# A change to a kernel

A Trainium2 kernel in Tile for eight cores. Each change is traced through the code before it is run; then its result is given, and at the end why.

## The inputs

From the reference program:

~~~python
D_MODEL = 4096
BATCH = 1
SEQ = 256
DEPTH = 1
MEM_LEN = 256
HEAD_DIM = 128
DIL_GROUPS = ((128, 1), (512, 4), (2048, 16))
ATTN_WIDTH = 3 * D_MODEL // 8
CONV_WIDTH = 3 * D_MODEL // 8
XATTN_WIDTH = D_MODEL // 4
MIX_WIDTH = ATTN_WIDTH + CONV_WIDTH + XATTN_WIDTH
N_ATTN_HEADS = ATTN_WIDTH // HEAD_DIM
HEADS_PER_DIL = N_ATTN_HEADS // len(DIL_GROUPS)
N_XATTN_HEADS = 4
XATTN_HEAD_DIM = XATTN_WIDTH // N_XATTN_HEADS
CONV_K = 3
IN_COLS = 4 * ATTN_WIDTH + 4 * CONV_WIDTH + 2 * XATTN_WIDTH
BLOCK = 128
ROPE_THETA = 10000.0
EPS = 1e-6
NEG_INF = -1e30
kernel_name = "hybrid_dilated_conv_memory_layer"
_drawn_inputs = setup_float32
def setup_float32(seed: int = 0) -> dict:
    key = jax.random.key(0)
    ks = jax.random.split(key, 10)
    f32 = jnp.float32
    x = jax.random.normal(ks[0], (BATCH, SEQ, D_MODEL), f32)
    mem = jax.random.normal(ks[1], (BATCH, MEM_LEN, D_MODEL), f32)
    pre_norm = 1.0 + 0.05 * jax.random.normal(ks[2], (DEPTH, D_MODEL), f32)
    w_in = jax.random.normal(ks[3], (DEPTH, D_MODEL, IN_COLS), f32) * D_MODEL ** -0.5
    conv_w = jax.random.normal(ks[4], (DEPTH, CONV_K, CONV_WIDTH), f32) * CONV_K ** -0.5
    mem_norm = 1.0 + 0.05 * jax.random.normal(ks[5], (DEPTH, D_MODEL), f32)
    w_mem_kv = jax.random.normal(ks[6], (DEPTH, D_MODEL, 2 * XATTN_WIDTH), f32) * D_MODEL ** -0.5
    w_out = jax.random.normal(ks[7], (DEPTH, MIX_WIDTH, D_MODEL), f32) * MIX_WIDTH ** -0.5
    post_norm = 1.0 + 0.05 * jax.random.normal(ks[8], (DEPTH, D_MODEL), f32)
    return {"x": x, "mem": mem, "pre_norm": pre_norm, "w_in": w_in, "conv_w": conv_w,
            "mem_norm": mem_norm, "w_mem_kv": w_mem_kv, "w_out": w_out,
            "post_norm": post_norm}
def setup_float32(seed=0):
    import zlib
    import numpy as np
    out = dict(_drawn_inputs(seed))
    spreads = {}
    factors = {'mem_norm': 8.0}
    for name, (base, spread) in spreads.items():
        noise = np.random.default_rng([zlib.crc32(name.encode()), seed]).standard_normal(out[name].shape)
        drawn = base * np.exp(spread * noise) if base else spread * noise
        out[name] = __import__('jax').numpy.asarray(drawn.astype(out[name].dtype))
    for name, factor in factors.items():
        out[name] = (out[name] * factor).astype(out[name].dtype)
    return out
def setup_inputs():
    return {k: jnp.asarray(v).astype(jnp.bfloat16) for k, v in setup_float32(0).items()}
~~~

## The kernel

This version passes the check below. Parts that the changes do not touch are left out, as marked.

~~~python
from contextlib import ExitStack
import ml_dtypes
import numpy as np
import concourse.bass as bass
from concourse import mybir
from concourse.libnrt import (
    PhysicalAddress,
    get_dma_mask_from_physical,
    logical_to_physical_core_id,
)
BF = mybir.dt.bfloat16
F32 = mybir.dt.float32
F16 = mybir.dt.float16
ALU = mybir.AluOpType
ACTF = mybir.ActivationFunctionType
AX = mybir.AxisListType
POOL = mybir.EngineType.Pool
EPS = 1e-6
D = 4096
S = 256
DEPTH_A = 5
DEPTH_B = 4
DEPTH_C = 3
KT = 32
def input_shard_spec():
    chip = ("core_a", "core_b", "hbm")
    return {
        "w_out": (None, None, chip),
        "post_norm": (None, chip),
        "mem": (None, None, chip),
        "mem_norm": (None, chip),
        "w_mem_kv": (None, chip, None),
    }
def _rope_tables():
    def cs(half, pos):
        inv = 1.0 / (10000.0 ** (np.arange(half, dtype=np.float64) / half))
        ang = inv[:, None] * np.asarray(pos, np.float64)[None, :]
        return np.cos(ang), np.sin(ang)
# ... lines 39 to 44 left out
    one, zero = np.ones((128, S)), np.zeros((128, S))
# ... lines 46 to 52 left out
def _masks():
    out = np.zeros((2, 128, 3, S), np.float32)
    j = np.arange(S)[None, :]
    for h in range(2):
        i = np.arange(128)[:, None] + 128 * h
        for g, dil in enumerate((1, 4, 16)):
            d = i - j
            ok = (d >= 0) & (d % dil == 0) & (d // dil <= 128)
            out[h, :, g, :] = np.where(ok, 0.0, -1e30)
    return out.reshape(2, 128, 3 * S)
def _arm_targets(arm, n=4):
    node = arm.node_id_4
    r = arm.logical % 8
    chip = arm.logical - r
    got = {}
    for q in range(n):
        ph = logical_to_physical_core_id(chip + r - r % n + q, node, trn_type="TRN2")
        got[q] = (
            PhysicalAddress.from_phys(ph),
            get_dma_mask_from_physical(int(arm) % 128, ph),
        )
    return r, got
def _split_engines(masks, counts):
    taken, got = 0, []
    for mask, n in zip(masks, counts):
        free = [e for e in range(16) if mask >> e & 1 and not taken >> e & 1][:n]
        assert len(free) == n, (masks, counts)
        m = sum(1 << e for e in free)
        taken |= m
        got.append(m)
    return got
def kernel(tc, ins, outs):
# ... lines 85 to 91 left out
    pre = ins["pre_norm"]
# ... lines 93 to 99 left out
    identf_d = nc.inline_tensor(ident_np, name="ident_f")
    ident_d = nc.inline_tensor(ident_np.astype(ml_dtypes.bfloat16), name="ident_b")
    sel_np = np.zeros((2, 128, 2), np.float32)
    sel_np[0, :, 0] = 1.0
    sel_np[1, :, 0] = 0.5
    sel_np[1, :, 1] = 0.5
    sel_d = nc.inline_tensor(sel_np, name="sel_tab")
    def core_idx(eng):
        pid = eng.partition_id()
        return eng.snap(pid // 2), eng.snap(pid // 4), eng.snap(pid % 4), eng.snap(pid % 2)
    with ExitStack() as es:
        consts = es.enter_context(tc.sbuf_pool(name="consts", bufs=1))
        wpool = es.enter_context(tc.sbuf_pool(name="wts", bufs=10))
        big = es.enter_context(tc.sbuf_pool(name="big", bufs=1))
        work = es.enter_context(tc.sbuf_pool(name="work", bufs=2))
        one = es.enter_context(tc.sbuf_pool(name="one", bufs=1))
        psum = es.enter_context(tc.psum_pool(name="ps", bufs=6))
        psum_t = es.enter_context(tc.psum_pool(name="pst", bufs=2))
        can1 = one.tile([128, 2816], BF, name="can1")
        can2 = one.tile([128, 2, 2, 2, 128], BF, name="can2")
        yAall = one.tile([128, 8, 5, 128], BF, name="yAall")
        can3 = one.tile([128, 2, 258], BF, name="can3")
        can4 = one.tile([128, 258], BF, name="can4")
        yTall = one.tile([128, 8, 2, 128], BF, name="yTall")
        yHall = one.tile([128, 8, 128], BF, name="yHall")
        mall = big.tile([128, 8, 516], BF, name="mall", tag="f0")
        mmsg = big.tile([128, 8, 516], BF, name="mmsg", tag="f1")
        ces = ExitStack()
        cc = ces.enter_context(
            tc.collective(
                replica_groups=groups,
                shared_outs=[t[:] for t in (can1, can2, can3, can4, yAall, yTall, yHall, mall)],
                sems=8,
            )
        )
        gam = consts.tile([32, 128], BF, name="gam")
        gmm = consts.tile([4, 128], BF, name="gmm")
        ident = consts.tile([128, 128], BF, name="ident")
        nc.scalar.dma_start(out=gmm[:], in_=memn[0].rearrange("(j p) -> j p", p=128))
        nc.scalar.dma_start(out=ident[:], in_=ident_d[:, :])
        nc.scalar.dma_start(out=gam[:], in_=pre[0].rearrange("(j p) -> j p", p=128))
        eps = consts.tile([128, 1], F32, name="eps")
        nc.gpsimd.memset(eps[:], EPS)
        j_s, s_s, m_s, h_s = core_idx(nc.sync)
        j_p, s_p, m_p, h_p = core_idx(nc.gpsimd)
        mhalf = consts.tile([128, 2], F32, name="mhalf")
        nc.gpsimd.memset(mhalf[:], -0.5)
        gcv = consts.tile([16, 128], BF, name="gcv")
        nc.vector.memset(gcv[:], 0.0)
        for t in range(3):
            nc.gpsimd.dma_start(
                out=gcv[5 * t : 5 * t + 3, :], in_=conv_w[:, bass.ds(j_p * 384 + t * 128, 128)]
            )
        sel = consts.tile([128, 2], F32, name="sel")
# ... lines 154 to 156 left out
        xn = [big.tile([128, D], BF, name="xn%d" % t) for t in range(2)]
        mn = one.tile([128, 2, 512], BF, name="mn", tag="mn")
        loads = []
        def load(dst, src, depth):
            ins_ = nc.sync.dma_start(out=dst, in_=src)
            if len(loads) >= 10:
                tc.add_manual_dep(
                    ins_.ins, loads[-depth].ins.name,
                    mybir.DependencyInfo(mybir.DependencyClass.Sync, mybir.DependencyReason.DATA),
                    reason="bounded queue",
                )
            loads.append(ins_)
        m_v = mem.rearrange("(t p) d -> p t d", p=128)
        wa = w_in[:, 0:6144].rearrange("(kt p) (m g s c) -> p kt m g s c", p=128, m=4, g=3, s=2)
        wx = w_in[:, 12288:14336].rearrange("(kt p) (q s b c) -> p kt q s b c", p=128, q=2, s=2, b=2)
        wm = w_mkv.rearrange("(kt p) c -> p kt c", p=128)
        wc = w_in[:, 6144:12288].rearrange("(kt p) (s c) -> p kt s c", p=128, s=4)
        wo = w_out.rearrange("(kt p) c -> p kt c", p=128)
        mq_s = nc.sync.snap(m_s // 2)
        identf = consts.tile([128, 128], F32, name="identf")
        tab = consts.tile([128, 6, S], F32, name="rope")
        tab16 = consts.tile([128, 6, S], F16, name="rope16")
        mask = consts.tile([128, 3 * S], BF, name="mask")
        gpost = consts.tile([128, 512], BF, name="gpost")
        def load_x(c):
            for t in range(2):
                load(
                    xn[t][:, c * 512 : (c + 1) * 512],
                    x[t * 128 : (t + 1) * 128, c * 512 : (c + 1) * 512],
                    DEPTH_A,
                )
        load(mn[:], m_v, DEPTH_A)
        w2 = []
        for c in range(2):
            w = wpool.tile([128, 4, 1024], BF, name="w")
            for e in range(4):
                load(
                    w[:, :, e * 256 : (e + 1) * 256],
                    wm[:, :, c * 1024 + e * 256 : c * 1024 + (e + 1) * 256], DEPTH_A)
            w2.append(w)
            if c == 0:
                load_x(0)
        w1 = []
        for c in range(8):
            w = wpool.tile([128, 4, 1024], BF, name="w")
            ks = slice(4 * c, 4 * c + 4)
            for g in range(3):
                load(
                    w[:, :, g * 256 : (g + 1) * 256],
                    wa[:, ks, bass.ds(m_s, 1), g, bass.ds(s_s, 1), :].rearrange(
                        "p k o i d -> p k (o i d)"
                    ), DEPTH_A)
                if g == (1 if c == 0 else 0) and c < 7:
                    load_x(c + 1)
            load(
                w[:, :, 768:1024],
                wx[
                    :, ks, bass.ds(mq_s, 1), bass.ds(s_s, 1), bass.ds(h_s, 1), :
                ].rearrange("p k o i b d -> p k (o i b d)"), DEPTH_A)
            w1.append(w)
            if c == 2:
                load(identf[:], identf_d[:, :], DEPTH_A)
                load(
                    tab16[:, 4:6],
                    rope_d[bass.ds(m_s, 1), 4:6].rearrange("o t p s -> p (o t) s"),
                    DEPTH_A,
                )
            if c == 5:
                load(
                    tab16[:, 0:4],
                    rope_d[bass.ds(m_s, 1), 0:4].rearrange("o t p s -> p (o t) s"),
# ... lines 228 to 233 left out
        while k0 < KT:
            n = min(5, KT - k0)
            w = wpool.tile([128, n, 2, 384], BF, name="w")
# ... lines 237 to 257 left out
        for pair in rows:
            w = wpool.tile([128, 8, 512], BF, name="w")
            for e in range(4):
                load(
                    w[:, 2 * e : 2 * e + 2],
                    pair[e // 2][:, 2 * (e % 2) : 2 * (e % 2) + 2, :],
                    DEPTH_C,
                )
            w5.append(w)
        wz = consts.tile([128, 256], BF, name="wz")
        nc.vector.memset(wz[:], 0.0)
        wps = psum_t.tile([128, 256], F32, name="tp")
        for n in range(17):
            nc.tensor.matmul(wps[:], lhsT=wz[:, 0:128], rhs=wz[:], start=True, stop=True)
        def per_partition(src, n, nm):
            ps = psum_t.tile([128, n], BF, name="tp")
            nc.tensor.transpose(ps[:], src[:], ident[0:n, 0:n])
            dst = consts.tile([128, n], F32, name=nm)
            nc.vector.tensor_copy(dst[:], ps[:])
            return dst
        gmT = per_partition(gmm, 4, "gmT")
        xT = big.tile([128, KT, S], BF, name="xT")
        def transpose_in(src, c0, dst, g, split=False):
            tp = psum_t.tile([128, 4, S], BF, name="tp")
            for k in range(4):
                for t in range(2):
                    col = c0 + k * 128
                    nc.tensor.transpose(
                        tp[:, k, t * 128 : (t + 1) * 128], src(t)[:, col : col + 128], ident[:]
                    )
            if split:
                for k in range(4):
                    nc.vector.tensor_scalar(
                        dst[:, k], tp[:, k], g[:, k : k + 1], None, op0=ALU.mult
                    )
                return
            nc.vector.tensor_tensor(
                out=dst, in0=tp[:], in1=g.unsqueeze(2).to_broadcast([128, 4, S]), op=ALU.mult
            )
        pe_order = ExitStack()
        pe_order.enter_context(tc.manual_schedule(engines={mybir.EngineType.PE, mybir.EngineType.Activation, mybir.EngineType.DVE}))
        def x_in(c):
            transpose_in(lambda t: xn[t], c * 512, xT[:, 4 * c : 4 * c + 4, :], gT[:, 4 * c : 4 * c + 4])
        def rstd(ss, nm):
            v = one.tile([128, 2], F32, name=nm + "v")
            nc.vector.tensor_scalar(v[:], ss[:], 1.0 / D, EPS, op0=ALU.mult, op1=ALU.add)
            nc.gpsimd.tensor_tensor(out=v[:], in0=v[:], in1=mhalf[:], op=ALU.pow)
            rb = one.tile([128, 2, 128], F32, name=nm + "rb", tag="rb")
            nc.vector.tensor_copy(rb[:], v[:].unsqueeze(2).to_broadcast([128, 2, 128]))
            return rb
        def on_all(rb, nm):
            bps = psum_t.tile([128, S], F32, name="tp")
            for t in range(2):
                nc.tensor.matmul(
                    bps[:, t * 128 : (t + 1) * 128], lhsT=rb[:, t], rhs=identf[:],
                    start=True, stop=True,
                )
            rbc = one.tile([128, S], F32, name=nm + "rbc")
            nc.vector.tensor_copy(rbc[:], bps[:])
            return rbc
        xsp = one.tile([128, 2, 8], F32, name="xsp")
        def x_sq(c):
            for t in range(2):
                junk = one.tile([128, 1024], BF, name="junk", tag="ctz")
                nc.scalar.activation(
                    junk[:, 0:512], xn[t][:, c * 512 : (c + 1) * 512], ACTF.Square,
                    accum_out=xsp[:, t, c : c + 1],
                )
        def th(ap):
            return ap.rearrange("p (t s) -> p t s", t=2)
        def rope_pair(a0, a1, cos, sin, outs_):
            for o, (p, q, op) in enumerate(((a0, a1, ALU.subtract), (a1, a0, ALU.add))):
                t1 = work.tile([128, 2, S], F32, name="t1")
                t2 = work.tile([128, 2, S], F32, name="t2")
                nc.vector.tensor_tensor(out=t1[:, 0], in0=p, in1=cos, op=ALU.mult)
                nc.vector.tensor_tensor(out=t2[:, 0], in0=q, in1=sin, op=ALU.mult)
                nc.vector.tensor_tensor(out=outs_[o], in0=th(t1[:, 0]), in1=th(t2[:, 0]), op=op)
        def group_exchange(dst_tile, moves, recv):
            for arm in tc.SwitchCoreId([POOL], n=256):
                r, tgt = _arm_targets(arm)
                lst = moves(r % 4)
                ms = _split_engines([tgt[q][1] for q, *_ in lst], [n for *_, n in lst])
                cc.remote_dma_fused(
                    [
                        bass.RemoteDMATransfer(
                            dma_engine_mask=m,
                            srcs=[s_],
                            dsts=[
                                bass.Dst(
                                    d_, rid=tgt[q][0].rid, pnc=tgt[q][0].pnc, write_sem=recv.sem
                                )
                            ],
                            alu_op=bass.HOSTGEN_ALU_COPY,
                        )
                        for (q, d_, s_, _), m in zip(lst, ms)
                    ]
                )
            cc.wait_inc(recv, 16, acquire=[dst_tile[:]])
        def f2(ap):
            return ap.rearrange("p a b -> p (a b)")
        def f3(ap):
            return ap.rearrange("p a b c -> p (a b c)")
        mT = one.tile([128, 4, S], BF, name="mT", tag="mR")
        transpose_in(lambda t: mn[:, t], 0, mT[:], gmT[:], True)
        for n in range(3):
            nc.tensor.matmul(wps[:], lhsT=wz[:, 0:128], rhs=wz[:], start=True, stop=True)
        gT = per_partition(gam, 32, "gT")
        for j in range(8):
            ps = psum.tile([128, 2, S], F32, name="acc")
# ... lines 367 to 381 left out
        ms = one.tile([128, 2], F32, name="ms")
        for t in range(2):
            junk = one.tile([128, 1024], BF, name="junk", tag="ctz")
            nc.scalar.activation(
                junk[:, 0:512], mn[:, t, :], ACTF.Square, accum_out=ms[:, t : t + 1]
            )
        msb = ms[:].unsqueeze(1).to_broadcast([128, 8, 2])
        nc.vector.tensor_copy(mmsg[:, :, 512:514], msb)
        nc.vector.tensor_tensor(
            out=mmsg[:, :, 514:516], in0=msb, in1=mmsg[:, :, 512:514], op=ALU.subtract
        )
        inc = cc.remote_dma_broadcast_einops(
            mall[:], mmsg[:], remote_sem=cc.sems[0], rearrange="R p S f -> S p R f"
        )
        cc.wait_inc(cc.sems[0], inc, acquire=[mall[:]])
        msum = one.tile([128, 2, S], F32, name="msum", tag="sc")
        mem_rows = {}
        def mem_sum(u):
            nc.vector.tensor_reduce(
                msum[:, u, :],
                mall[:, :, u * S : (u + 1) * S].rearrange("p r s -> p s r"),
                axis=AX.X,
                op=ALU.add,
            )
        def mem_rms():
            mss = one.tile([128, 2], F32, name="mss")
            nc.vector.tensor_reduce(
                mss[:],
                mall[:, :, 512:516].rearrange("p r (a t) -> p t r a", t=2),
                axis=AX.XY,
                op=ALU.add,
            )
            return rstd(mss, "m")
        def mem_tab(rb):
            rm = on_all(rb, "m")
            for q in range(4, 6):
                nc.gpsimd.tensor_tensor(out=tab[:, q, :], in0=tab16[:, q, :], in1=rm[:], op=ALU.mult)
        def mem_rope():
            mM = one.tile([128, 2, 2, 128], BF, name="mM", tag="mn")
            rope_pair(
                msum[:, 0, :], msum[:, 1, :], tab[:, 4, :], tab[:, 5, :],
                [mM[:, :, 0, :], mM[:, :, 1, :]],
            )
            def moves2(m):
                d_ = f3(can2[:, 1 - m // 2])
                return [(2 * (m % 2) + h, d_, f3(mM[:]), 8) for h in range(2)]
            group_exchange(can2, moves2, cc.sems[2])
        acc1 = [psum.tile([128, 2, S], F32, name="acc") for _ in range(4)]
        x_sq(0)
        for c in range(8):
            if 0 < c < 7:
                x_in(c + 1)
            if c < 7:
                x_sq(c + 1)
            if c == 3:
                rbm = mem_rms()
                mem_sum(0)
            if c == 4:
                mem_tab(rbm)
                mem_sum(1)
            if c == 5:
                mem_rope()
            if c == 6:
                xss = one.tile([128, 2], F32, name="xss")
                nc.vector.tensor_reduce(xss[:], xsp[:], axis=AX.X, op=ALU.add)
                rbx = rstd(xss, "x")
            if c == 7:
                rx = on_all(rbx, "x")
                for q in range(4):
                    nc.gpsimd.tensor_tensor(
                        out=tab[:, q, :], in0=tab16[:, q, :], in1=rx[:], op=ALU.mult
                    )
            steps = [(k, u) for k in range(4) for u in range(8)]
            if c in (0, 7):
                steps = [(k, 2 * v + e) for v in range(4) for k in range(4) for e in range(2)]
            for n_, (k, u) in enumerate(steps):
                if c == 0 and n_ == 8:
                    x_in(1)
                kk = 4 * c + k
                nc.tensor.matmul(
                    acc1[u // 2][:, u % 2, :],
                    lhsT=w1[c][:, k, u * 128 : (u + 1) * 128],
                    rhs=xT[:, kk, :],
                    start=(kk == 0 and u % 2 == 0),
                    stop=(kk == KT - 1),
                    skip_group_check=True,
                )
        fin = [big.tile([128, 8, 516], BF, name="fin%d" % t, tag="f%d" % t) for t in range(2)]
        for f in fin:
            nc.gpsimd.memset(f[:].bitcast(mybir.dt.uint32), 0)
        mR = one.tile([128, 2, 2, 3, 128], BF, name="mR", tag="mR")
        mX = one.tile([128, 2, 2, 128], BF, name="mX")
        def acc(u):
            return acc1[u // 2][:, u % 2, :]
        for g in range(3):
            t1 = work.tile([128, 2, S], F32, name="t1")
            t2 = work.tile([128, 2, S], F32, name="t2")
            def tb(q, lo, hi):
                return tab[lo:hi, q, :].unsqueeze(1).to_broadcast([hi - lo, 2, S])
# ... lines 481 to 496 left out
        def moves1(m):
            lst = []
            for q in range(4):
                a, h = divmod(q, 2)
                if m in (1, 2):
                    lst.append((q, cK if m == 1 else cV, f3(mR[:, a]), 3))
                else:
                    lst.append((q, cQ if m == 0 else cZ, f2(mR[:, a, h]), 3))
            for h in range(2):
                lst.append((2 * (m % 2) + h, cQX if m < 2 else cZX, f2(mX[:, h]), 2))
            return lst
        group_exchange(can1, moves1, cc.sems[1])
        yA = one.tile([128, 5, 128], BF, name="yA")
        def softmax(sc_ap, n, scale, nm):
            nmx = one.tile([128, 1], F32, name=nm + "nmx")
# ... lines 512 to 514 left out
            p = one.tile([128, n], BF, name=nm + "p")
            ssum = one.tile([128, 1], F32, name=nm + "sum")
# ... lines 517 to 519 left out
            rs = one.tile([128, 1], F32, name=nm + "rs")
            nc.vector.reciprocal(rs[:], ssum[:])
            dg = one.tile([128, 128], BF, name=nm + "dg", tag=nm + "dg")
# ... lines 523 to 525 left out
        def self_scores():
# ... lines 527 to 529 left out
            sc = one.tile([128, 3, S], F32, name="sc", tag="sc")
            sps0 = psum.tile([128, 2, S], F32, name="acc")
            sps1 = psum.tile([128, 2, S], F32, name="acc")
# ... lines 533 to 546 left out
            vps = psum_t.tile([128, 6, 128], BF, name="tp")
            for t in range(2):
                for g in range(3):
                    nc.tensor.transpose(vps[:, t * 3 + g, :], v4[:, t, g, :], ident[:])
            vt = one.tile([128, 6, 128], BF, name="vt")
            nc.vector.tensor_copy(vt[:], vps[:])
            att.update(p=p, dg=dg, vt=vt)
        def self_probs():
            p, dg = att["p"], att["dg"]
            pT = one.tile([128, 6, 128], BF, name="pT")
            for half in range(2):
                pps = psum.tile([128, 3, 128], F32, name="acc")
                for b in range(3):
                    blk = half * 3 + b
                    nc.tensor.matmul(
                        pps[:, b, :], lhsT=p[:, blk * 128 : (blk + 1) * 128], rhs=dg[:],
                        start=True, stop=True, skip_group_check=True,
                    )
                nc.scalar.copy(pT[:, half * 3 : half * 3 + 3, :], pps[:])
            zz = one.tile([128, 5, 128], F32, name="zz")
            zcat = can1[:, 1920:2304].rearrange("p (g s) -> p g s", g=3)
            nc.scalar.activation(zz[:, 0:3, :], zcat, ACTF.Tanh, scale=0.5)
            zxc = cZX.rearrange("p (g s) -> p g s", g=2)
            nc.scalar.activation(zz[:, 3:5, :], zxc, ACTF.Tanh, scale=0.5)
            nc.vector.scalar_tensor_tensor(
                out=zz[:, 0:3, :], in0=zz[:, 0:3, :], scalar=1.0, in1=zcat, op0=ALU.add, op1=ALU.mult
            )
            nc.vector.scalar_tensor_tensor(
                out=zz[:, 3:5, :], in0=zz[:, 3:5, :], scalar=1.0, in1=zxc, op0=ALU.add, op1=ALU.mult
            )
            att.update(pT=pT, zz=zz)
        def self_out():
            vt, pT, zz = att["vt"], att["pT"], att["zz"]
            ops = psum.tile([128, 3, 128], F32, name="acc")
# ... lines 581 to 590 left out
        def mem_scores():
# ... lines 592 to 594 left out
            xps = psum.tile([128, S], F32, name="acc")
            for t in range(2):
                for u in range(2):
                    nc.tensor.matmul(
                        xps[:, t * 128 : (t + 1) * 128], lhsT=qx[:, u, :], rhs=mk[:, t, u, :],
                        start=(u == 0), stop=(u == 1), skip_group_check=True,
                    )
            px, dgx = softmax(xps[:], S, 256.0**-0.5, "x")
            mvps = psum_t.tile([128, 4, 128], BF, name="tp")
            for t in range(2):
                for u in range(2):
                    nc.tensor.transpose(mvps[:, t * 2 + u, :], mv[:, t, u, :], ident[:])
            mvt = one.tile([128, 4, 128], BF, name="mvt")
            nc.vector.tensor_copy(mvt[:], mvps[:])
            att.update(px=px, dgx=dgx, mvt=mvt)
        def mem_probs():
            px, dgx = att["px"], att["dgx"]
            pxps = psum.tile([128, 2, 128], F32, name="acc")
            for t in range(2):
                nc.tensor.matmul(
                    pxps[:, t, :], lhsT=px[:, t * 128 : (t + 1) * 128], rhs=dgx[:],
                    start=True, stop=True, skip_group_check=True,
                )
            pxT = one.tile([128, 2, 128], BF, name="pxT")
            nc.scalar.copy(pxT[:], pxps[:])
            att.update(pxT=pxT)
        def mem_out():
            mvt, pxT, zz = att["mvt"], att["pxT"], att["zz"]
            oxps = psum.tile([128, 2, 128], F32, name="acc")
# ... lines 624 to 635 left out
            )
            cc.wait_inc(cc.sems[3], inc, acquire=[yAall[:]])
        def conv_half(a0, a1, n, nm):
            rb_ = rx[:].unsqueeze(1).to_broadcast([128, n, S])
            bz = one.tile([128, n, S], F32, name="cbz")
            nc.vector.tensor_tensor(out=bz[:], in0=a1, in1=rb_, op=ALU.mult)
            tz = one.tile([128, n, S], F32, name="ctz", tag="ctz")
            nc.scalar.activation(tz[:], bz[:], ACTF.Tanh, scale=0.5)
            nc.gpsimd.tensor_tensor(out=bz[:], in0=bz[:], in1=rb_, op=ALU.mult)
            nc.vector.tensor_scalar(
                tz[:], tz[:], sel[:, 1:2], sel[:, 0:1], op0=ALU.mult, op1=ALU.add
            )
            nc.vector.tensor_tensor(out=bz[:], in0=bz[:], in1=tz[:], op=ALU.mult)
            pr = one.tile([128, n, 2 + S], BF, name=nm + "pr")
            nc.vector.memset(pr[:, :, 0:2], 0.0)
            nc.vector.tensor_tensor(out=pr[:, :, 2 : 2 + S], in0=a0, in1=bz[:], op=ALU.mult)
            return pr
        def conv_moves(pr, dst, n):
            def moves(m):
                h = m % 2
                lst = []
                for q in range(2):
                    for t in range(n):
                        lst.append(
                            (m - h + q, dst[t][:, 0:130], pr[:, t, 128 * q : 128 * q + 130], 8 // n)
                            if h == 0
                            else (
                                m - h + q, dst[t][:, 130:258],
                                pr[:, t, 2 + 128 * q : 130 + 128 * q], 8 // n,
                            )
                        )
                return lst
            return moves
        def conv_y(src, ts, y):
            for src_, t, y_ in zip(src, ts, y):
                cwt = gcT[:, 5 * t : 5 * t + 3]
                tmp = work.tile([128, 128], F32, name="ccv")
                nc.vector.tensor_scalar(tmp[:], src_[:, 0:128], cwt[:, 0:1], None, op0=ALU.mult)
                for j in (1, 2):
                    nc.vector.scalar_tensor_tensor(
                        out=tmp[:], in0=src_[:, j : j + 128], scalar=cwt[:, j : j + 1], in1=tmp[:],
                        op0=ALU.mult, op1=ALU.add,
                    )
                nc.vector.tensor_tensor(out=y_, in0=tmp[:], in1=src_[:, 130:258], op=ALU.mult)
        gps = psum_t.tile([128, 16], BF, name="tp")
        nc.tensor.transpose(gps[:], gcv[:], ident[0:16, 0:16])
        gcT = consts.tile([128, 16], F32, name="gcT")
        nc.vector.tensor_copy(gcT[:], gps[:])
        acc3 = [psum.tile([128, 2, S], F32, name="acc") for _ in range(2)]
        hooks = {23: self_scores, 25: mem_scores, 29: self_probs, 31: mem_probs}
        for kk in range(KT):
            if kk in hooks:
                hooks[kk]()
            for q in range(2):
                for t in range(2):
                    nc.tensor.matmul(
                        acc3[q][:, t, :],
                        lhsT=w3[kk // 5][:, kk % 5, q, t * 128 : (t + 1) * 128],
                        rhs=xT[:, kk, :],
                        start=(kk == 0 and t == 0),
                        stop=(kk == KT - 1),
                        skip_group_check=True,
                    )
        dT = [can3[:, t] for t in range(2)]
        def conv_T_half():
            prT = conv_half(acc3[0][:], acc3[1][:], 2, "T")
            group_exchange(can3, conv_moves(prT, dT, 2), cc.sems[4])
        def conv_T_out():
            yT = one.tile([128, 2, 128], BF, name="yT")
            conv_y(dT, (0, 1), [yT[:, t] for t in range(2)])
            inc = cc.remote_dma_broadcast_einops(
                yTall[:], yT[:], remote_sem=cc.sems[5], repeat="R p t s -> S p R t s"
            )
            cc.wait_inc(cc.sems[5], inc, acquire=[yTall[:]])
        acc4 = psum.tile([128, 2, S], F32, name="acc")
        hooks = {2: self_out, 4: mem_out, 5: conv_T_half}
        for kk in range(KT):
            if kk in hooks:
                hooks[kk]()
            for q in range(2):
                nc.tensor.matmul(
                    acc4[:, q, :],
                    lhsT=w3[kk // 5][:, kk % 5, q, 256:384],
                    rhs=xT[:, kk, :],
                    start=(kk == 0 and q == 0),
                    stop=(kk == KT - 1),
                    skip_group_check=True,
                )
        prH = conv_half(acc4[:, 0:1, :], acc4[:, 1:2, :], 1, "H")
        group_exchange(can4, conv_moves(prH, [can4[:]], 1), cc.sems[7])
        def conv_H_out():
            yH = one.tile([128, 128], BF, name="yH")
            conv_y([can4[:]], (2,), [yH[:]])
            inc = cc.remote_dma_broadcast_einops(
                yHall[:], yH[:], remote_sem=cc.sems[6], repeat="R p s -> S p R s"
            )
            cc.wait_inc(cc.sems[6], inc, acquire=[yHall[:]])
        conv_T_out()
        conv_H_out()
        warm = consts.tile([128, 1], F32, name="warm")
        nc.scalar.activation(warm[:], eps[:], ACTF.Sqrt)
        PARTS = ((0, 384), (384, 512))
        po = [[psum.tile([128, b - a], F32, name="acc") for a, b in PARTS] for _ in range(2)]
        def project(t, lo_, hi_, parts=(0, 1)):
            order = []
            for kt in range(12):
                order.append((kt // 8, kt % 8, yAall[:, 2 * (kt % 4) + t, kt // 4, :]))
            for kt in range(8):
                order.append(
# ... lines 745 to 763 left out
        cc = ces.enter_context(
            tc.collective(replica_groups=groups, shared_outs=[f[:] for f in fin], sems=2)
        )
        def gather(t):
            msg = work.tile([128, 516], BF, name="msg")
            sqj = one.tile([128, 1024], BF, name="junk", tag="ctz")
# ... lines 770 to 778 left out
            for arm in tc.SwitchCoreId([POOL], n=256):
                r, tgt = _arm_targets(arm, 8)
                def send(q, slots, n, width):
                    pa, mask = tgt[q]
                    ms = _split_engines([mask] * len(slots), [n] * len(slots))
                    cc.remote_dma_fused(
                        [
                            bass.RemoteDMATransfer(
                                dma_engine_mask=m,
                                srcs=[msg[:, 0:width].bitcast(mybir.dt.uint32)],
                                dsts=[
                                    bass.Dst(
                                        fin[t][:, slot, 0:width].bitcast(mybir.dt.uint32), rid=pa.rid, pnc=pa.pnc,
                                        write_sem=recv.sem,
                                    )
                                ],
                                alu_op=bass.HOSTGEN_ALU_COPY,
                            )
                            for slot, m in zip(slots, ms)
                        ]
                    )
                send(0, [r], 8, 516)
                if r:
                    for e in range(4):
                        send(r, [2 * e, 2 * e + 1], 8, 4)
            cc.wait_inc(recv, 64, acquire=[fin[t][:]])
        def scale_of(t):
            parts = fin[t][:, :, 512:516].bitcast(F32)
            v = work.tile([128, 1], F32, name="fv")
            nc.vector.tensor_reduce(v[:], parts, axis=AX.XY, op=ALU.add)
            nc.scalar.activation(v[:], v[:], ACTF.Sqrt, scale=1.0 / D, bias=eps[:])
            nc.vector.reciprocal(v[:], v[:])
            return v
        def store(t, r0, n, ot):
            nc.sync.dma_start(
                out=out[t * 128 : (t + 1) * 128, r0 * 512 : (r0 + n) * 512],
                in_=ot[:, 0:n].rearrange("p r c -> p (r c)"),
            )
        def finish(t, v, r0, n):
            ot = wpool.tile([128, 4, 512], BF, name="w")
            nc.vector.scalar_tensor_tensor(
                out=ot[:, 0:n],
                in0=fin[t][:, r0 : r0 + n, 0:512],
                scalar=v[:],
                in1=xn[t][:, r0 * 512 : (r0 + n) * 512].rearrange("p (r c) -> p r c", r=n),
                op0=ALU.mult,
                op1=ALU.add,
            )
            store(t, r0, n, ot)
        def finish_pe_x(t, r0, n):
            got = []
            for r in range(r0, r0 + n):
                ps = psum.tile([128, 512], F32, name="acc")
                nc.tensor.matmul(
                    ps[:], lhsT=ident[:], rhs=xn[t][:, r * 512 : (r + 1) * 512],
                    start=True, stop=False,
                )
                got.append(ps)
            return got
        def finish_pe(t, v, r0, pieces, acc_):
            dv = one.tile([128, 128], BF, name="dv", tag="adg")
            nc.vector.tensor_scalar(dv[:], ident[:], v[:], None, op0=ALU.mult)
            r = 0
            for n in pieces:
                ot = wpool.tile([128, 4, 512], BF, name="w")
# ... lines 844 to 868 left out
~~~

## The check

Each version is built for the chip and then run in the instruction-level simulator with its race detector on. The run must end, and the outputs must be finite and agree with the reference within bounds. A version can fail by a data race, a semaphore race, a deadlock, NaN or inf, wrong values, a read of memory that it has not written, or a refusal by the build. The simulator fills memory that was never written with NaN and refuses most reads of bytes that still belong to an earlier tile. Tile gives a tile its slot at its first write; tiles of one tag take their slots in the order in which the code first writes them, while other ready work may be reordered; a deadlock over slots is found when the kernel is built.

## Change 1, to the kernel above

~~~diff
--- before.py
+++ after.py
@@ -9,6 +9,7 @@
     logical_to_physical_core_id,
 )
 BF = mybir.dt.bfloat16
+U32 = mybir.dt.uint32
 F32 = mybir.dt.float32
 F16 = mybir.dt.float16
 ALU = mybir.AluOpType
@@ -22,6 +23,7 @@
 DEPTH_B = 4
 DEPTH_C = 3
 KT = 32
+XS = 2048
 def input_shard_spec():
     chip = ("core_a", "core_b", "hbm")
     return {
@@ -106,7 +108,7 @@
     sel_d = nc.inline_tensor(sel_np, name="sel_tab")
     def core_idx(eng):
         pid = eng.partition_id()
-        return eng.snap(pid // 2), eng.snap(pid // 4), eng.snap(pid % 4), eng.snap(pid % 2)
+        return eng.snap(pid), eng.snap(pid // 2), eng.snap(pid // 4), eng.snap(pid % 4), eng.snap(pid % 2)
     with ExitStack() as es:
         consts = es.enter_context(tc.sbuf_pool(name="consts", bufs=1))
         wpool = es.enter_context(tc.sbuf_pool(name="wts", bufs=10))
@@ -123,25 +125,30 @@
         yTall = one.tile([128, 8, 2, 128], BF, name="yTall")
         yHall = one.tile([128, 8, 128], BF, name="yHall")
         mall = big.tile([128, 8, 516], BF, name="mall", tag="f0")
+        xg = big.tile([128, 8, 516], BF, name="xg")
         mmsg = big.tile([128, 8, 516], BF, name="mmsg", tag="f1")
         ces = ExitStack()
         cc = ces.enter_context(
             tc.collective(
                 replica_groups=groups,
-                shared_outs=[t[:] for t in (can1, can2, can3, can4, yAall, yTall, yHall, mall)],
-                sems=8,
+                shared_outs=[t[:] for t in (can1, can2, can3, can4, yAall, yTall, yHall, mall, xg)],
+                sems=9,
             )
         )
         gam = consts.tile([32, 128], BF, name="gam")
         gmm = consts.tile([4, 128], BF, name="gmm")
         ident = consts.tile([128, 128], BF, name="ident")
+        nc.scalar.dma_start(out=ident[:], in_=ident_d[:, :])
         nc.scalar.dma_start(out=gmm[:], in_=memn[0].rearrange("(j p) -> j p", p=128))
-        nc.scalar.dma_start(out=ident[:], in_=ident_d[:, :])
         nc.scalar.dma_start(out=gam[:], in_=pre[0].rearrange("(j p) -> j p", p=128))
         eps = consts.tile([128, 1], F32, name="eps")
         nc.gpsimd.memset(eps[:], EPS)
-        j_s, s_s, m_s, h_s = core_idx(nc.sync)
-        j_p, s_p, m_p, h_p = core_idx(nc.gpsimd)
+        i_s, j_s, s_s, m_s, h_s = core_idx(nc.sync)
+        i_p, j_p, s_p, m_p, h_p = core_idx(nc.gpsimd)
+        gxs = consts.tile([2, 128], BF, name="gxs")
+        nc.gpsimd.dma_start(
+            out=gxs[:], in_=pre[0, bass.ds(XS + i_p * 256, 256)].rearrange("(j p) -> j p", p=128)
+        )
         mhalf = consts.tile([128, 2], F32, name="mhalf")
         nc.gpsimd.memset(mhalf[:], -0.5)
         gcv = consts.tile([16, 128], BF, name="gcv")
@@ -166,6 +173,7 @@
                     reason="bounded queue",
                 )
             loads.append(ins_)
+            return ins_
         m_v = mem.rearrange("(t p) d -> p t d", p=128)
         wa = w_in[:, 0:6144].rearrange("(kt p) (m g s c) -> p kt m g s c", p=128, m=4, g=3, s=2)
         wx = w_in[:, 12288:14336].rearrange("(kt p) (q s b c) -> p kt q s b c", p=128, q=2, s=2, b=2)
@@ -196,6 +204,7 @@
             w2.append(w)
             if c == 0:
                 load_x(0)
+        xs = one.tile([128, 2, 256], BF, name="xs", tag="pT")
         w1 = []
         for c in range(8):
             w = wpool.tile([128, 4, 1024], BF, name="w")
@@ -206,7 +215,7 @@
                     wa[:, ks, bass.ds(m_s, 1), g, bass.ds(s_s, 1), :].rearrange(
                         "p k o i d -> p k (o i d)"
                     ), DEPTH_A)
-                if g == (1 if c == 0 else 0) and c < 7:
+                if g == (1 if c == 0 else 0) and c < 3:
                     load_x(c + 1)
             load(
                 w[:, :, 768:1024],
@@ -214,6 +223,12 @@
                     :, ks, bass.ds(mq_s, 1), bass.ds(s_s, 1), bass.ds(h_s, 1), :
                 ].rearrange("p k o i b d -> p k (o i b d)"), DEPTH_A)
             w1.append(w)
+            if c == 0:
+                load(
+                    xs[:],
+                    x[:, bass.ds(XS + i_s * 256, 256)].rearrange("(t p) d -> p t d", p=128),
+                    DEPTH_A,
+                )
             if c == 2:
                 load(identf[:], identf_d[:, :], DEPTH_A)
                 load(
@@ -275,24 +290,25 @@
             dst = consts.tile([128, n], F32, name=nm)
             nc.vector.tensor_copy(dst[:], ps[:])
             return dst
-        gmT = per_partition(gmm, 4, "gmT")
-        xT = big.tile([128, KT, S], BF, name="xT")
-        def transpose_in(src, c0, dst, g, split=False):
-            tp = psum_t.tile([128, 4, S], BF, name="tp")
-            for k in range(4):
+        xT = big.tile([128, XS // 128, S], BF, name="xT")
+        def xk(kk):
+            if kk < XS // 128:
+                return xT[:, kk, :]
+            n = kk - XS // 128
+            return xg[:, n // 2, (n % 2) * S : (n % 2 + 1) * S]
+        def transpose_raw(src, c0, n):
+            tp = psum_t.tile([128, n, S], BF, name="tp")
+            for k in range(n):
                 for t in range(2):
                     col = c0 + k * 128
                     nc.tensor.transpose(
                         tp[:, k, t * 128 : (t + 1) * 128], src(t)[:, col : col + 128], ident[:]
                     )
-            if split:
-                for k in range(4):
-                    nc.vector.tensor_scalar(
-                        dst[:, k], tp[:, k], g[:, k : k + 1], None, op0=ALU.mult
-                    )
-                return
+            return tp
+        def transpose_in(src, c0, dst, g, n=4):
+            tp = transpose_raw(src, c0, n)
             nc.vector.tensor_tensor(
-                out=dst, in0=tp[:], in1=g.unsqueeze(2).to_broadcast([128, 4, S]), op=ALU.mult
+                out=dst, in0=tp[:], in1=g.unsqueeze(2).to_broadcast([128, n, S]), op=ALU.mult
             )
         pe_order = ExitStack()
         pe_order.enter_context(tc.manual_schedule(engines={mybir.EngineType.PE, mybir.EngineType.Activation, mybir.EngineType.DVE}))
@@ -315,7 +331,7 @@
             rbc = one.tile([128, S], F32, name=nm + "rbc")
             nc.vector.tensor_copy(rbc[:], bps[:])
             return rbc
-        xsp = one.tile([128, 2, 8], F32, name="xsp")
+        xsp = one.tile([128, 2, XS // 512], F32, name="xsp")
         def x_sq(c):
             for t in range(2):
                 junk = one.tile([128, 1024], BF, name="junk", tag="ctz")
@@ -358,7 +374,10 @@
         def f3(ap):
             return ap.rearrange("p a b c -> p (a b c)")
         mT = one.tile([128, 4, S], BF, name="mT", tag="mR")
-        transpose_in(lambda t: mn[:, t], 0, mT[:], gmT[:], True)
+        mps = transpose_raw(lambda t: mn[:, t], 0, 4)
+        gmT = per_partition(gmm, 4, "gmT")
+        for k in range(4):
+            nc.vector.tensor_scalar(mT[:, k], mps[:, k], gmT[:, k : k + 1], None, op0=ALU.mult)
         for n in range(3):
             nc.tensor.matmul(wps[:], lhsT=wz[:, 0:128], rhs=wz[:], start=True, stop=True)
         gT = per_partition(gam, 32, "gT")
@@ -385,15 +404,32 @@
             nc.scalar.activation(
                 junk[:, 0:512], mn[:, t, :], ACTF.Square, accum_out=ms[:, t : t + 1]
             )
-        msb = ms[:].unsqueeze(1).to_broadcast([128, 8, 2])
-        nc.vector.tensor_copy(mmsg[:, :, 512:514], msb)
-        nc.vector.tensor_tensor(
-            out=mmsg[:, :, 514:516], in0=msb, in1=mmsg[:, :, 512:514], op=ALU.subtract
-        )
-        inc = cc.remote_dma_broadcast_einops(
-            mall[:], mmsg[:], remote_sem=cc.sems[0], rearrange="R p S f -> S p R f"
-        )
-        cc.wait_inc(cc.sems[0], inc, acquire=[mall[:]])
+        def mem_share():
+            nc.vector.tensor_copy(
+                mmsg[:, :, 512:516].bitcast(F32), ms[:].unsqueeze(1).to_broadcast([128, 8, 2])
+            )
+            inc = cc.remote_dma_broadcast_einops(
+                mall[:].bitcast(U32), mmsg[:].bitcast(U32), remote_sem=cc.sems[0],
+                rearrange="R p S f -> S p R f",
+            )
+            cc.wait_inc(cc.sems[0], inc, acquire=[mall[:]])
+        def x_share():
+            gxT = per_partition(gxs, 2, "gxT")
+            xmsg = one.tile([128, 516], BF, name="xmsg", tag="zz")
+            transpose_in(
+                lambda t: xs[:, t], 0, xmsg[:, 0:512].rearrange("p (k s) -> p k s", k=2), gxT[:], 2
+            )
+            for t in range(2):
+                junk = one.tile([128, 1024], BF, name="junk", tag="ctz")
+                nc.scalar.activation(
+                    junk[:, 0:256], xs[:, t, :], ACTF.Square,
+                    accum_out=xmsg[:, 512 + 2 * t : 514 + 2 * t].bitcast(F32),
+                )
+            inc = cc.remote_dma_broadcast_einops(
+                xg[:].bitcast(U32), xmsg[:].bitcast(U32), remote_sem=cc.sems[8],
+                repeat="R p f -> S p R f",
+            )
+            cc.wait_inc(cc.sems[8], inc, acquire=[xg[:]])
         msum = one.tile([128, 2, S], F32, name="msum", tag="sc")
         mem_rows = {}
         def mem_sum(u):
@@ -407,8 +443,8 @@
             mss = one.tile([128, 2], F32, name="mss")
             nc.vector.tensor_reduce(
                 mss[:],
-                mall[:, :, 512:516].rearrange("p r (a t) -> p t r a", t=2),
-                axis=AX.XY,
+                mall[:, :, 512:516].bitcast(F32).rearrange("p r t -> p t r"),
+                axis=AX.X,
                 op=ALU.add,
             )
             return rstd(mss, "m")
@@ -429,23 +465,31 @@
         acc1 = [psum.tile([128, 2, S], F32, name="acc") for _ in range(4)]
         x_sq(0)
         for c in range(8):
-            if 0 < c < 7:
+            if 0 < c < 3:
                 x_in(c + 1)
-            if c < 7:
+            if c < 3:
                 x_sq(c + 1)
+            if c == 1:
+                x_share()
             if c == 3:
+                mem_share()
+            if c == 5:
                 rbm = mem_rms()
                 mem_sum(0)
-            if c == 4:
+            if c == 6:
                 mem_tab(rbm)
                 mem_sum(1)
-            if c == 5:
-                mem_rope()
-            if c == 6:
                 xss = one.tile([128, 2], F32, name="xss")
+                xsg = one.tile([128, 2], F32, name="xsg")
                 nc.vector.tensor_reduce(xss[:], xsp[:], axis=AX.X, op=ALU.add)
+                nc.vector.tensor_reduce(
+                    xsg[:], xg[:, :, 512:516].bitcast(F32).rearrange("p r t -> p t r"),
+                    axis=AX.X, op=ALU.add,
+                )
+                nc.vector.tensor_tensor(out=xss[:], in0=xss[:], in1=xsg[:], op=ALU.add)
                 rbx = rstd(xss, "x")
             if c == 7:
+                mem_rope()
                 rx = on_all(rbx, "x")
                 for q in range(4):
                     nc.gpsimd.tensor_tensor(
@@ -461,14 +505,14 @@
                 nc.tensor.matmul(
                     acc1[u // 2][:, u % 2, :],
                     lhsT=w1[c][:, k, u * 128 : (u + 1) * 128],
-                    rhs=xT[:, kk, :],
+                    rhs=xk(kk),
                     start=(kk == 0 and u % 2 == 0),
                     stop=(kk == KT - 1),
                     skip_group_check=True,
                 )
         fin = [big.tile([128, 8, 516], BF, name="fin%d" % t, tag="f%d" % t) for t in range(2)]
         for f in fin:
-            nc.gpsimd.memset(f[:].bitcast(mybir.dt.uint32), 0)
+            nc.gpsimd.memset(f[:].bitcast(U32), 0)
         mR = one.tile([128, 2, 2, 3, 128], BF, name="mR", tag="mR")
         mX = one.tile([128, 2, 2, 128], BF, name="mX")
         def acc(u):
@@ -553,7 +597,7 @@
             att.update(p=p, dg=dg, vt=vt)
         def self_probs():
             p, dg = att["p"], att["dg"]
-            pT = one.tile([128, 6, 128], BF, name="pT")
+            pT = one.tile([128, 6, 128], BF, name="pT", tag="pT")
             for half in range(2):
                 pps = psum.tile([128, 3, 128], F32, name="acc")
                 for b in range(3):
@@ -563,7 +607,7 @@
                         start=True, stop=True, skip_group_check=True,
                     )
                 nc.scalar.copy(pT[:, half * 3 : half * 3 + 3, :], pps[:])
-            zz = one.tile([128, 5, 128], F32, name="zz")
+            zz = one.tile([128, 5, 128], F32, name="zz", tag="zz")
             zcat = can1[:, 1920:2304].rearrange("p (g s) -> p g s", g=3)
             nc.scalar.activation(zz[:, 0:3, :], zcat, ACTF.Tanh, scale=0.5)
             zxc = cZX.rearrange("p (g s) -> p g s", g=2)
@@ -604,7 +648,7 @@
             for t in range(2):
                 for u in range(2):
                     nc.tensor.transpose(mvps[:, t * 2 + u, :], mv[:, t, u, :], ident[:])
-            mvt = one.tile([128, 4, 128], BF, name="mvt")
+            mvt = one.tile([128, 4, 128], BF, name="mvt", tag="mvt")
             nc.vector.tensor_copy(mvt[:], mvps[:])
             att.update(px=px, dgx=dgx, mvt=mvt)
         def mem_probs():
@@ -676,7 +720,8 @@
                         out=tmp[:], in0=src_[:, j : j + 128], scalar=cwt[:, j : j + 1], in1=tmp[:],
                         op0=ALU.mult, op1=ALU.add,
                     )
-                nc.vector.tensor_tensor(out=y_, in0=tmp[:], in1=src_[:, 130:258], op=ALU.mult)
+                last = nc.vector.tensor_tensor(out=y_, in0=tmp[:], in1=src_[:, 130:258], op=ALU.mult)
+            return last
         gps = psum_t.tile([128, 16], BF, name="tp")
         nc.tensor.transpose(gps[:], gcv[:], ident[0:16, 0:16])
         gcT = consts.tile([128, 16], F32, name="gcT")
@@ -691,7 +736,7 @@
                     nc.tensor.matmul(
                         acc3[q][:, t, :],
                         lhsT=w3[kk // 5][:, kk % 5, q, t * 128 : (t + 1) * 128],
-                        rhs=xT[:, kk, :],
+                        rhs=xk(kk),
                         start=(kk == 0 and t == 0),
                         stop=(kk == KT - 1),
                         skip_group_check=True,
@@ -716,7 +761,7 @@
                 nc.tensor.matmul(
                     acc4[:, q, :],
                     lhsT=w3[kk // 5][:, kk % 5, q, 256:384],
-                    rhs=xT[:, kk, :],
+                    rhs=xk(kk),
                     start=(kk == 0 and q == 0),
                     stop=(kk == KT - 1),
                     skip_group_check=True,
@@ -724,14 +769,28 @@
         prH = conv_half(acc4[:, 0:1, :], acc4[:, 1:2, :], 1, "H")
         group_exchange(can4, conv_moves(prH, [can4[:]], 1), cc.sems[7])
         def conv_H_out():
-            yH = one.tile([128, 128], BF, name="yH")
-            conv_y([can4[:]], (2,), [yH[:]])
+            yH = one.tile([128, 128], BF, name="yH", tag="mvt")
+            last = conv_y([can4[:]], (2,), [yH[:]])
             inc = cc.remote_dma_broadcast_einops(
                 yHall[:], yH[:], remote_sem=cc.sems[6], repeat="R p s -> S p R s"
             )
             cc.wait_inc(cc.sems[6], inc, acquire=[yHall[:]])
+            return last
         conv_T_out()
-        conv_H_out()
+        yH_last = conv_H_out()
+        for e in range(2):
+            for t in range(2):
+                ld = load(
+                    xn[t][:, XS + e * 1024 : XS + (e + 1) * 1024],
+                    x[t * 128 : (t + 1) * 128, XS + e * 1024 : XS + (e + 1) * 1024],
+                    DEPTH_C,
+                )
+                if not (e or t):
+                    tc.add_manual_dep(
+                        ld.ins, yH_last.ins.name,
+                        mybir.DependencyInfo(mybir.DependencyClass.Sync, mybir.DependencyReason.DATA),
+                        reason="after the sends",
+                    )
         warm = consts.tile([128, 1], F32, name="warm")
         nc.scalar.activation(warm[:], eps[:], ACTF.Sqrt)
         PARTS = ((0, 384), (384, 512))
@@ -785,10 +844,10 @@
                         [
                             bass.RemoteDMATransfer(
                                 dma_engine_mask=m,
-                                srcs=[msg[:, 0:width].bitcast(mybir.dt.uint32)],
+                                srcs=[msg[:, 0:width].bitcast(U32)],
                                 dsts=[
                                     bass.Dst(
-                                        fin[t][:, slot, 0:width].bitcast(mybir.dt.uint32), rid=pa.rid, pnc=pa.pnc,
+                                        fin[t][:, slot, 0:width].bitcast(U32), rid=pa.rid, pnc=pa.pnc,
                                         write_sem=recv.sem,
                                     )
                                 ],
~~~

### Trace

1. The diff, in order.
- `U32` and `XS = 2048` are added. `core_idx` also returns the raw `pid`, and both callers unpack five values.
- `xg` [128,8,516] BF joins `big` and `shared_outs`; `sems` goes from 8 to 9.
- The ident DMA moves before the gmm DMA, and `gxs` [2,128] is loaded from `pre`.
- `load` returns its instruction. `xs` takes tag "pT". `load_x` stops at chunk 3, and an `xs` load is added after c == 0.
- `per_partition(gmm...)` moves from before the manual schedule to after the mem transposes. `xT` shrinks to 16 k-tiles. `xk`, `transpose_raw` and the n argument appear.
- `xsp` shrinks to [128,2,4]. The mem part becomes `mps = transpose_raw(...)`, then `gmT`, then four scalings.
- `mem_share` and `x_share` are defined, using sems[0] and sems[8]. `mem_rms` reads fp32 pairs.
- The c loop is rescheduled, and the matmuls use `xk(kk)`.
- Tags "pT", "zz" and "mvt" are shared with `xs`, `xmsg` and `yH`.
- `conv_y` returns its last instruction, and `conv_H_out` returns that of its `conv_y`. The upper half of `xn` is loaded late, behind a manual dependency.

2. Indices and ids. `core_idx` returns pid, pid//2, pid//4, pid%4 and pid%2, against `i_s, j_s, s_s, m_s, h_s`; the old names keep their values. `xs` takes columns 2048 + 256·pid. For kk = 16, `xk` gives n = 0, so slot 0, columns 0:256. For kk = 23, n = 7 gives slot 3, columns 256:512, which is x column 2048 + 3·256 + 128 = 2944 = 23·128. For kk = 31, n = 15 gives slot 7, 256:512. This agrees if the broadcast's R axis is the sender's index, the same use `mall` and `yTall` already make of it.

3. Shapes of the packed tails. A row of 516 bf16 is 1032 bytes, or 258 uint32 words. Columns 512:516 bitcast to fp32 are two values, matching `ms` broadcast to [128,8,2]. In `xmsg`, t = 0 writes 512:514 and t = 1 writes 514:516, one fp32 each at bytes 1024 and 1028, both multiples of 4. The reduction `"p r t -> p t r"` over X sums eight cores. Columns 0:512 of `xmsg` come from `transpose_in` with n = 2, so the whole row is written before it is sent.

4. Is `xg` read before it is filled? `x_share` runs at c == 1 and its `cc.wait_inc(cc.sems[8], inc, acquire=[xg[:]])` precedes in code the first reading at c == 4, kk = 16. `xT` now covers kk 0 to 15: x_in(0), whose call would lie in the left-out lines, x_in(1) inside c == 0, x_in(2) at c == 1 and x_in(3) at c == 2. The printed order fits.

5. Semaphores. `sems=9` covers indices 0 to 8, and index 8 appears only in `x_share`. Each old index keeps one use, so no wait gains a second incrementing stream.

6. SBUF space. `xT` gives back 16·256·2 = 8192 bytes per partition and `xg` takes 8·516·2 = 8256. `gxs` and `gxT` add a few hundred bytes. `xs` (1024) fits in "pT" (1536), `xmsg` (1032) in "zz" (2560), and `yH` (256) replaces a tile of its own. Growth is small; the total cannot be formed.

7. Slots of `psum_t`. The pool is `psum_pool(name="pst", bufs=2)`, and `wps`, `ps`, `tp` and `bps` all carry name "tp". That they share one tag is confirmed by the bank count: "acc" has 6 slots and "tp" has 2, which fills the 8 banks the Trainium skill's PSUM page gives. A [128,4,256] bf16 tile is 2048 bytes, exactly one bank.

8. First writes under "tp", in code order, in the new version.
- `wps` gets slot A at the 17 warm-up matmuls.
- `mps = transpose_raw(lambda t: mn[:, t], 0, 4)` gets slot B at its first transpose.
- `gmT = per_partition(gmm, 4, "gmT")` creates `ps = psum_t.tile([128, n], BF, name="tp")`, a third tile of that tag.

Is A or B free when `nc.tensor.transpose(ps[:], src[:], ident[0:n, 0:n])` needs it?

9. Slot B. The readers of `mps` are the four `nc.vector.tensor_scalar(mT[:, k], mps[:, k], gmT[:, k : k + 1], ...)`. They need `gmT`, which `nc.vector.tensor_copy(dst[:], ps[:])` writes from the third tile. B therefore cannot be released until the third tile has been written and copied.

10. Slot A. `wps` is not finished after the 17 matmuls: after the scalings the code still has `for n in range(3): nc.tensor.matmul(wps[:], ...)`. A tile's release depends on all its accessors, so A stays held until those three have run.

11. Could those three matmuls run ahead of the gmm transpose? They depend only on `wz` and the earlier writes of `wps`, so a free scheduler could lift them and release A. They lie, however, after `pe_order.enter_context(tc.manual_schedule(engines={mybir.EngineType.PE, ...}))`, as does the moved gmm transpose. With PE held to the written order, the transpose stands before them. The transpose waits for A or B; A waits for matmuls behind the transpose; B waits for DVE work that needs the transpose. The cycle is closed.

12. Why the order before the change closed: `gmT` was made first, with `wps` in A and `ps` in B. The copy into `dst` ended `ps`, B went to the mem transposes, and the scalings that read them needed only a finished `gmT`. The three matmuls then followed, so at most two "tp" tiles were alive. The new order makes three mutually needed ones. Step 7's bank count also excludes a spare slot.

13. Remaining places. In `x_share`, `gxT`'s `ps` is copied out before the n = 2 transposes, and `wps` has no later printed use, so two slots would do there. `xs` is read by transposes and squares long before `pT` is written in `self_probs`. `mvt` is consumed in `mem_out` (left out in part) in the acc4 loop, before `yH`. `mem_rope` at c == 7 follows `mem_tab` and both `mem_sum` calls at c == 6.

14. Late loads of `xn`. Columns 2048:4096 are written by four loads, e = 0 covering 2048:3072 and e = 1 covering 3072:4096, ahead in code of the finish readers. The first waits for `yH_last`, a DVE instruction that needs no later SP load. The weight loads stand earlier in code. No second cycle shows.

15. Weighing. The addressing, semaphores and tag reuses hold on the printed lines. The slot cycle of steps 8 to 11 lies early and involves no data value; it follows from two slots, three live "tp" tiles and the PE order. The only reservation is how strictly `manual_schedule` holds PE to the written order. The forecast is a deadlock over PSUM slots, found while the kernel is built.

Verdict before the run: it deadlocks (chance of passing: 8 in 100).

### Result

The version deadlocked.

~~~text
concourse.bass_interp.DeadlockException: Deadlock detected!
Tile fin0_1053 (needed by I-1055, InstMemset from kernel.py::515) is waiting for a slot of tag 'f0' of pool 'big' (bufs=1); all of that tag's slots are held by mall_122.
Tile tp_312 (needed by I-313, InstMatmult from kernel.py::289) is waiting for a slot of tag 'tp' (without tag= or offset=, a tile's tag is its name) of pool 'pst' (bufs=2); all of that tag's slots are held by tp_280, tp_303.
Tile w_224 (needed by I-225, InstDMACopy from kernel.py::168) is waiting for a slot of tag 'w' (without tag= or offset=, a tile's tag is its name) of pool 'wts' (bufs=10); all of that tag's slots are held by w_160, w_167, w_173, w_181, w_188, w_197, w_202, w_207, w_213, w_218.
If the tiles on a line above must be live at the same time, raise bufs= for their tag or give some of them another tag.
Core 0, ins I-226, InstDMACopy from kernel.py::168 deadlocked waiting for instruction I-225, InstDMACopy from kernel.py::168 to start in instruction I-226
Core 0, ins I-227, InstDMACopy from kernel.py::168 deadlocked waiting for instruction I-226, InstDMACopy from kernel.py::168 to start in instruction I-227
Core 0, ins I-232, InstDMACopy from kernel.py::168 deadlocked waiting for instruction I-225, InstDMACopy from kernels/t
~~~

## Trying a fix

Steps 8 to 11 found it: tp_312 is the `ps` of `gmT`, tp_280 is `wps`, tp_303 is `mps` (eight transposes, 304 to 311). Lines `fin0_1053` and `w_224` follow from the stall. `gmT` needs a bank outside "tp"; six "acc" slots stand unused there.

~~~diff
--- before.py
+++ after.py
@@ -285,6 +285,6 @@
         for n in range(17):
             nc.tensor.matmul(wps[:], lhsT=wz[:, 0:128], rhs=wz[:], start=True, stop=True)
-        def per_partition(src, n, nm):
-            ps = psum_t.tile([128, n], BF, name="tp")
+        def per_partition(src, n, nm, pool=psum_t, tag="tp"):
+            ps = pool.tile([128, n], BF, name=tag)
             nc.tensor.transpose(ps[:], src[:], ident[0:n, 0:n])
             dst = consts.tile([128, n], F32, name=nm)
@@ -376,5 +376,5 @@
         mT = one.tile([128, 4, S], BF, name="mT", tag="mR")
         mps = transpose_raw(lambda t: mn[:, t], 0, 4)
-        gmT = per_partition(gmm, 4, "gmT")
+        gmT = per_partition(gmm, 4, "gmT", psum, "acc")
         for k in range(4):
             nc.vector.tensor_scalar(mT[:, k], mps[:, k], gmT[:, k : k + 1], None, op0=ALU.mult)
~~~

The gmm transpose now takes an "acc" slot before the memory products need any, so it waits neither for the later `wps` matmuls nor for the scalings of `mps`. Its copy frees the slot at once. No bank is added, and the written order of the change stays. The remaining risk is a second fault in the new exchanges, the late `xn` loads or left-out lines that the build deadlock hid. Chance of passing: 77 in 100.

The patched version passed the check.

The run confirms that a bank outside "tp" for the `ps` of `gmT` ends the deadlock and that no second fault shows in the simulator; the patched version was not run on a chip. The patch cures the fault and keeps the new order. It gives up one "acc" slot until the copy into `gmT` is done. Making `gmT` ahead of `mps` should also break the cycle, but undoes that line of the change.

## Why change 1 failed

The rule is release per tile: a PSUM slot becomes free only when every accessor of its tile has run, the late ones included, and under `tc.manual_schedule` PE cannot bring those forward. The message bears it out: `wps` and `mps` hold both slots when the `ps` of `gmT` needs one, and the readers of `mps` need `gmT`. Before the change `gmT` was made ahead of the memory transposes, so its `ps` had been copied out before `mps` needed the slot.

On a chip. The build stops while the instructions are being ordered, so no program exists and nothing reaches a chip.

The trace in hindsight. Steps 8 to 11 decided it. Step 13 is false in one point: `mem_sum(0)` is called at c == 5, and only `mem_sum(1)` at c == 6. `mem_rope` at c == 7 still follows both, so the conclusion there stands. The reservation in step 15 about `manual_schedule` is settled as far as the outcome goes: the three `wps` matmuls did not free the slot. The pass of the patched version, which differs only in the pool and tag of the `ps` behind `gmT`, leaves the places closed in steps 2 to 6, 13 and 14 without fault in the simulator. Step 4 leaned on left-out lines for x_in(0), and step 13 for `mem_out`; both said so.

To carry over. When a change moves the first write of a tile behind that of another tile of its tag whose readers need its result, count the tiles of that tag alive at that point, including any whose last use comes later on an engine held to the written order.
